# A change to a kernel

A Trainium2 kernel in Tile. Each change is traced through the code before it is run; then its result is given, and at the end why.

## The inputs

From the reference program:

~~~python
D_MODEL = 1024
BATCH = 1
SEQ = 1024
DEPTH = 1
GRID_W = 64
CTX_LEN = 256
H_A = 8
KV_A = 2
G_A = H_A // KV_A
DH_A = 64
WINDOW = 128
BLOCK = 128
BAND = BLOCK + 2 * WINDOW
H_B = 8
NOPE_B = 64
ROPE_B = 32
V_B = 64
Q_RANK = 384
KV_RANK = 256
MLA_SCALE = (NOPE_B + ROPE_B) ** -0.5
W_QA = H_A * DH_A
W_KA = KV_A * DH_A
W_VA = KV_A * DH_A
IN_WIDTHS = (W_QA, W_KA, W_VA, Q_RANK, KV_RANK, ROPE_B)
IN_DIM = sum(IN_WIDTHS)
SPLIT_POINTS = tuple(int(v) for v in np.cumsum(IN_WIDTHS)[:-1])
MIX_DIM = H_A * DH_A + H_B * V_B
N_EXPERTS = 16
CAP_FACTOR = 2
D_FF = 512
ROPE_BASE = 10000.0
EPS = 1e-6
CHUNK = 64
GDN_HEADS = 4
GDN_DK = 128
GDN_DV = 128
GDN_CONV = 4
ATT_HEADS = 8
ATT_DH = 64
ATT_BAND = 9
REL_CLIP = 128
D_FF_2 = 2816
FFN_CONV = 3
KEY_A = GDN_HEADS * GDN_DK
VAL_A = GDN_HEADS * GDN_DV
WIDTH_B = ATT_HEADS * ATT_DH
IN_SIZES = (KEY_A, KEY_A, VAL_A, VAL_A, GDN_HEADS, GDN_HEADS,
            WIDTH_B, WIDTH_B, WIDTH_B, D_MODEL, D_MODEL)
D_IN = sum(IN_SIZES)
def setup_inputs(seed=0):
    out = dict(first_inputs(seed))
    for name, value in second_inputs(seed + 1).items():
        if name != "x":
            out[name + "_2"] = value
    return out
def setup_inputs(seed=0):
    import zlib
    import numpy as np
    out = dict(_drawn_inputs(seed))
    spreads = {}
    factors = {'ctx': 2.696,
     'b_mod': 6.66,
     'norm_attn': 8.0,
     'norm_ffn': 6.896,
     'sink': 8.0,
     'q_norm': 8.0,
     'kv_norm': 8.0,
     'w_q_up': 2.856,
     'norm_mix_w_2': 4.714,
     'gdn_norm_w_2': 7.558,
     'norm_ffn_w_2': 13.36,
     'conv_ffn_b_2': 14.256,
     'norm_final_w_2': 7.48,
     'rel_bias_2': 3.419}
    for name, (base, spread) in spreads.items():
        noise = np.random.default_rng([zlib.crc32(name.encode()), seed]).standard_normal(out[name].shape)
        drawn = base * np.exp(spread * noise) if base else spread * noise
        out[name] = __import__('jax').numpy.asarray(drawn.astype(out[name].dtype))
    for name, factor in factors.items():
        out[name] = (out[name] * factor).astype(out[name].dtype)
    return out
~~~

## The kernel

This version passes the check below. Parts that the changes do not touch are left out, as marked.

~~~python
import numpy as np
from contextlib import ExitStack
import concourse.bass as bass
import concourse.tile as tile
from concourse import mybir
F32 = mybir.dt.float32
F32R = mybir.dt.float32r
I32 = mybir.dt.int32
U32 = mybir.dt.uint32
AF = mybir.ActivationFunctionType
ALU = mybir.AluOpType
AX = mybir.AxisListType
# ... lines 13 to 15 left out
COLS = {}
# ... lines 17 to 25 left out
class Build:
    def __init__(self, tc, nc, I, out, dbg=None, upto=99):
        self.tc, self.nc, self.I, self.out = tc, nc, I, out
# ... lines 29 to 36 left out
        for _ in range(n):
            self.mm(ps, src[:, :128], src[:, :512], True, True)
    def col(self, name, j=0, n=1):
        o, _ = COLS[name]
# ... lines 41 to 64 left out
        for _ in range(3):
# ... lines 66 to 86 left out
    def consts(self, es):
        nc, tc, I = self.nc, self.tc, self.I
# ... lines 89 to 91 left out
        self.sm = es.enter_context(tc.tile_pool(name="small", bufs=2))
        self.pb = es.enter_context(tc.tile_pool(name="psbig", bufs=2, space=PSUM))
        self.ps = es.enter_context(tc.tile_pool(name="psone", bufs=1, space=PSUM))
# ... lines 95 to 101 left out
    def pt(self, i):
        return self.ps.tile([128, 512], F32, name=f"t{i}")
    def pa(self, lo=0, hi=4):
        self.rot += 1
        return self.pt(lo + self.rot % (hi - lo))
    pq = pa
    def mod_slab(self, pool, s, ps, bufs):
        nc, I = self.nc, self.I
        for hf in range(2):
# ... lines 111 to 133 left out
        pt = self.pa()
# ... lines 135 to 141 left out
    def norm1(self, xp):
        nc, tc, I = self.nc, self.tc, self.I
# ... lines 144 to 150 left out
        A = cp.tile([128, 8, 2], F32, name="A_a")
# ... lines 152 to 203 left out
    def pool(self, name, side="left", **kw):
        return self.tc.tile_pool(name=name, bufs=1, side=side, reuse_waits="tile", **kw)
# ... lines 206 to 216 left out
                raw = pool.tile([128, rk, n], F32, name=tag + "raw", bufs=rawbufs)
# ... lines 218 to 226 left out
    def phase_win(self):
        nc, tc, I = self.nc, self.tc, self.I
        exst, xp = self.opool("xst", "right")
# ... lines 230 to 249 left out
        with self.pool("t0") as st:
# ... lines 251 to 256 left out
            def gemm_t0(g):
# ... lines 258 to 273 left out
                if g:
                    kr = s[:, :, 256:288]
                    t1 = self.sm.tile([128, 2, 32], F32, name="kt1", bufs=1)
                    t2 = self.sm.tile([128, 2, 32], F32, name="kt2", bufs=1)
# ... lines 278 to 389 left out
    def fm_rope(self, st, w, c0, fin, table, half, scale=1.0):
        ps = self.big()
        self.gemm_fm(ps, w, c0, self.h)
        self.rope(st, ps, table, half, fin, scale=scale)
    def rope(self, st, ps, table, half, fin, scale=1.0):
        nc = self.nc
        mask = [(i + half if (i % (2 * half)) < half else i - half) for i in range(32)]
        for hf in range(2):
# ... lines 398 to 406 left out
        nc, tc, I = self.nc, self.tc, self.I
# ... lines 408 to 440 left out
        return dict(b=b, k0=k0, nb=nb, P=[], nm=sm.tile([128, 8], F32, name="nm"),
                    sm=sm.tile([128, 8], F32, name="mmx4"))
    def win_scores(self, wa, u, h, qs, ks, kl, identr, mask, ones, sink):
        nc = self.nc
        b, k0, nb, nm, sm = u["b"], u["k0"], u["nb"], u["nm"], u["sm"]
# ... lines 446 to 473 left out
    def win_pv(self, wa, u):
# ... lines 475 to 479 left out
        def turn(i, g):
# ... lines 481 to 504 left out
    def phase_up(self):
        nc, tc, I = self.nc, self.tc, self.I
# ... lines 507 to 511 left out
        with self.pool("up") as up:
            e2, u2 = self.opool("up2")
# ... lines 514 to 516 left out
            for hf in range(2):
                for k in range(3):
                    s = slice(hf * 512, (hf + 1) * 512)
                    self.split(qhi[:, k, s], qlo[:, k, s], self.cqT[:, k, s], lo_eng="pool" if k == 2 else "dve")
            wq = self.wq
            ropeB = u2.tile([128, 2, 1024], F32, name="ropeB")
            rst = u2.tile([128, 4, 512], F32, name="rst")
            nc.gpsimd.dma_start(ropeB, I["ropeB"].rearrange("p (a b) -> p a b", a=2))
            for i, m in enumerate((4, 5, 0, 1, 2, 3)):
                ps = self.big()
                self.gemm_fm(ps, wq, m * 128, (qhi, qlo), half_outer=i < 2)
                if m < 4:
                    nc.scalar.copy(self.qn[:, m], ps)
# ... lines 530 to 532 left out
            for k in range(2):
                raw = u2.tile([128, 1024], F32, name="wuraw", bufs=2)
                nc.sync.dma_start(raw, I["w_kv_up"][k * 128:(k + 1) * 128])
                self.split(*wk[k], raw)
            e2.close()
# ... lines 538 to 541 left out
            for m in range(4):
                ps = self.big()
                self.gemm_fm(ps, wk, m * 128, (khi, klo))
                nc.scalar.copy(self.kn[:, m, 0:1024], ps)
                p2 = self.pa()
                for k in range(2):
                    self.acc3(p2[:, :256], (wk[k][0][:, m * 128:(m + 1) * 128], wk[k][1][:, m * 128:(m + 1) * 128]),
                              (khi[:, k, 1024:1280], klo[:, k, 1024:1280]), k, k == 1)
                nc.vector.tensor_copy(self.kn[:, m, 1024:1280], p2[:, :256])
# ... lines 551 to 553 left out
            for t in range(10):
                if t < 8:
                    next(self.first)
                    next(self.first)
                ps = self.pa(0, 2)
# ... lines 559 to 561 left out
                nc.scalar.copy(self.Vb[:, t], ps)
# ... lines 563 to 570 left out
    def mla_init_k(self, s, w):
# ... lines 572 to 575 left out
        if w:
            nc.vector.tensor_sub(K[s, 1, 1][0:32], self.krT, K[s, 1, 0][0:32].bitcast(F32))
            nc.scalar.copy(K[s, 0, 1][64:96], K[s, 1, 1][0:32].bitcast(F32))
        else:
            nc.scalar.copy(K[s, 1, 0][0:32], self.krT)
            nc.scalar.copy(K[s, 0, 0][64:96], self.krT)
    def mla_init_q(self, s, w):
        self.zero(self.Q[s, 1, w][32:64])
    def mla_prep_k(self, p, w):
        nc, K, Q, M = self.nc, self.K, self.Q, self.M
        for e in range(2):
# ... lines 587 to 590 left out
            else:
                nc.scalar.copy(K[p % 2, e, 0][r], self.kn[r, p])
    def mla_prep_q(self, s, w):
        nc, K, Q, M = self.nc, self.K, self.Q, self.M
        p, hf = s // 2, s % 2
        cs = slice(hf * 512, (hf + 1) * 512)
        for e in range(2):
# ... lines 598 to 605 left out
            else:
                if e and s >= 3:
                    self.zero(q[32:33])
                nc.scalar.copy(q[r], self.qn[r, p, cs])
                (nc.gpsimd if s > 1 else nc.vector).tensor_copy(q[d], self.qrh[rr, h // 4, cs].bitcast(F32))
    def mla_row_max(self, s):
        nc, K, Q, M = self.nc, self.K, self.Q, self.M
        p = s // 2
        pt = self.pt(2 + s % 2)
        for qb in range(4):
            r = self.sm.tile([128, 8], F32, name="mm", bufs=4)
            for e in range(2):
                nr = 128 if e else 96
                for a in range(2):
# ... lines 620 to 628 left out
                    yield
        yield
        for qb in range(4):
            self.tp(pt[:, qb * 128:(qb + 1) * 128], M[qb])
        for e in range(2):
            m = slice(32, 33) if e else slice(96, 97)
            nc.scalar.copy(Q[s % 3, e, 0][m], pt[m])
            nc.vector.tensor_sub(Q[s % 3, e, 1][m], pt[m], Q[s % 3, e, 0][m].bitcast(F32))
        yield
    def mla_early(self):
# ... lines 639 to 655 left out
        self.first = self.mla_row_max(0)
    def phase_mla(self):
        nc, K, Q = self.nc, self.K, self.Q
        self.sc_mla = 96 ** -0.5
        with self.pool("ml") as ml:
# ... lines 661 to 663 left out
            for t, n, nm in ((Q, 512, "Q"), (K, 1280, "K")):
                for s in range(3 if t is Q else 2):
                    for e in range(2):
                        for w in range(2):
                            if (s, e, w) not in t:
                                t[s, e, w] = ml.tile([128, n], F32R, name=f"{nm}{s}{e}{w}")
            for _ in self.first:
                pass
# ... lines 672 to 678 left out
            order = self.tc.manual_schedule(engines={mybir.EngineType.PE})
            order.__enter__()
            for s in range(8):
                u = dict(p=s // 2, hf=s % 2, po=self.pt(2 + s % 2), P={}, acc=[None, None])
                gen = self.mla_row_max(s + 1) if s < 7 else iter(())
                for kt in range(10):
                    if s == 6 and kt == 1:
                        h, l = (self.uo.tile([128, 4, n], F32R, name=nm) for nm, n in (("qn", 1024), ("kn", 1280)))
                        h, l = (v.rearrange("p a b -> p (a b)") for v in (h, l))
                        self.w_o0 = []
                    if s == 6 and kt > 1:
# ... lines 690 to 694 left out
                        self.w_o0.append((h[:, c], l[:, c]))
# ... lines 696 to 699 left out
                    for e in range(2):
                        self.mla_scores(ml, K, Q, u, s, kt, e)
                        next(gen, None)
# ... lines 703 to 714 left out
            order.__exit__(None, None, None)
    def mla_scores(self, ml, K, Q, u, s, kt, e):
        nc = self.nc
        nr = 128 if e else 97
        ps = self.pa(0, 2)
# ... lines 720 to 722 left out
        for a, (k, q) in enumerate(((kh, qh), (kl, qh), (kh, ql))):
# ... lines 724 to 738 left out
    def mla_out(self, u, ones, rc):
# ... lines 740 to 744 left out
        nc.vector.tensor_mul(self.oT[:, 4 + u["p"], u["hf"] * 512:(u["hf"] + 1) * 512], u["po"], rc)
    def load_row(self, dst, src):
        self.nc.gpsimd.dma_start(dst, src.to_broadcast([128, 1024]))
    def phase_wout(self):
        nc, tc, I = self.nc, self.tc, self.I
        self.xacc = self.dp.tile([1024, 1024], F32, name="xacc")
        self.h2d = self.dp.tile([1024, 1024], F32, name="h2d")
        with self.pool("wo") as wo:
            h = [self.uo.tile([128, 2, 1024], F32R, name=nm).rearrange("p a (b c) -> p (a b) c", c=512)
                 for nm in ("qrh", "qrl")]
            l = self.vb.tile([128, 10, 512], F32R, name="Vb")
            W = [self.w_o0, [(h[k // 4][:, k % 4], l[:, k]) for k in range(8)]]
            for k in range(8):
                raw = wo.tile([128, 512], F32, name="woraw", bufs=7)
                nc.sync.dma_start(raw, I["w_out"][1, k * 128:(k + 1) * 128, :])
                self.split(*W[1][k], raw, lo_eng="pool" if k % 3 == 2 else "dve")
            ga, sh, af = [wo.tile([128, 1024], F32, name=f"mb{i}") for i in range(3)]
            for i, t in enumerate((ga, sh, af, self.gf)):
                nc.sync.dma_start(t, self.modd[:, i * 1024:(i + 1) * 1024].to_broadcast([128, 1024]))
            nfb = wo.tile([128, 1024], F32, name="xn", bufs=2)
            nc.sync.dma_start(nfb, I["norm_ffn"].to_broadcast([128, 1024]))
            nc.vector.scalar_tensor_tensor(af, af, 1.0, nfb, op0=ALU.add, op1=ALU.mult)
            wr = wo.tile([128, 8, 16], F32, name="wr")
            nc.sync.dma_start(wr, I["w_router"].rearrange("(a p) n -> p a n", p=128))
            wrs = wo.tile([128, 8, 32], F32R, name="wrs")
# ... lines 770 to 772 left out
            for t in range(8):
                H.append(self.wout_tile(wo, W, t, ga, sh, af))
                if t in (2, 4, 6):
                    self.logits(wo, H[:2], t - 2, wrs)
# ... lines 777 to 779 left out
            for i in range(2):
                self.logits(wo, H[i:i + 1], 6 + i, wrs)
            self.router_softmax(3, 4)
    def wout_tile(self, wo, W, t, ga, sh, af):
        nc, I = self.nc, self.I
        oh = wo.tile([128, 8, 128], F32R, name="oh", bufs=2)
        ol = wo.tile([128, 8, 128], F32R, name="ol", bufs=2)
        self.split(oh, ol, self.oT[:, :, t * 128:(t + 1) * 128], lo_eng="dve" if t else "pool")
        x = wo.tile([128, 1024], F32, name="x", bufs=2)
        (nc.gpsimd if t > 1 else nc.sync).dma_start(x, I["x"][t * 128:(t + 1) * 128, :])
        ss = self.sm.tile([128, 8], F32, name="ssx")[:, :2]
        xn = wo.tile([128, 1024], F32, name="xn", bufs=2)
        h2 = wo.tile([128, 1024], F32, name="h2", bufs=3)
        for n in range(2):
            ps = self.pa(0, 2)
# ... lines 795 to 809 left out
    def logits(self, wo, h2, t, wr):
# ... lines 811 to 813 left out
        nf = 4 // nt
        w = nt * 128
        for f0 in range(0, 8, nf):
            pt = self.big()[:, :512]
            for f in range(nf):
# ... lines 819 to 821 left out
            th = wo.tile([128, 512], F32R, name="th", bufs=2)
            tl = wo.tile([128, 512], F32R, name="tl", bufs=2)
            self.split(th, tl, pt)
            for f in range(nf):
# ... lines 826 to 829 left out
        lg = wo.tile([32, 256], F32, name="lg", bufs=2)[:, :w]
# ... lines 831 to 870 left out
    def phase_router(self):
        nc, tc, I = self.nc, self.tc, self.I
# ... lines 873 to 876 left out
        with self.pool("rt", "right") as rt:
            wk = [rt.tile([48, 512], F32, name=f"wk{i}") for i in range(2)]
            for a0 in range(0, 4, 2):
                pt = self.pa(0, 2)
# ... lines 881 to 894 left out
            pt = self.pa()
# ... lines 896 to 901 left out
            pj = self.pa()
# ... lines 903 to 905 left out
            B = rt.tile([128, 2, 16], F32, name="B")
            nc.vector.tensor_copy(B, pj[:, :32].rearrange("p (a b) -> p a b", a=2))
            sel = rt.tile([128, 16], F32, name="selm")
            nc.vector.tensor_tensor(sel, T[:, 0, :16], B[:, 0], op=ALU.is_ge)
            nc.vector.tensor_max(val, T[:, 0, :16], B[:, 0])
            nc.vector.tensor_sub(T[:, 1, :16], T[:, 1, :16], B[:, 1])
            nc.vector.tensor_mul(T[:, 1, :16], T[:, 1, :16], sel)
            nc.vector.tensor_add(idx, T[:, 1, :16], B[:, 1])
    def phase_moe(self):
        nc, tc, I = self.nc, self.tc, self.I
        with self.pool("mo") as mo:
# ... lines 917 to 938 left out
            def gate_up(e, x, kk, pgu):
                xh, xl = x
                for ps, nm in zip(pgu, ("w_gate", "w_up")):
                    w = first.pop((e, nm, kk), None) or gu_slab(e, nm, kk)
                    for a in range(4):
                        k = kk * 4 + a
# ... lines 945 to 960 left out
            def down(e, z):
                zh, zl = z
                py = self.big()
                for kk in range(2):
                    w = slab(I["w_down"][e, kk * 256:(kk + 1) * 256, :], 2, 1024, False)
                    for a in range(2):
                        k = kk * 2 + a
# ... lines 968 to 978 left out
            def gu_slab(e, nm, kk):
                on_pool = nm == "w_up" if e > 1 else e == 0 or (nm, kk) == ("w_gate", 0)
                return slab(I[nm][e, kk * 512:(kk + 1) * 512, :], 4, 512, on_pool)
            first = {}
            with tc.manual_schedule(engines={mybir.EngineType.Pool, mybir.EngineType.Activation}):
                for kk in range(2):
                    for nm in ("w_gate", "w_up"):
                        first[0, nm, kk] = gu_slab(0, nm, kk)
                first[1, "w_gate", 0] = gu_slab(1, "w_gate", 0)
                XG = {e: gather(e) for e in range(2)}
                X = {0: xprep(0)}
            with tc.manual_schedule(engines={mybir.EngineType.Pool}):
                Z, Y, zs = {}, {}, None
                for e in range(16):
# ... lines 993 to 998 left out
                    if e:
                        zs = zprep(Z[e - 1])
                    gate_up(e, X[e], 1, pgu)
                    Z[e] = act(pgu)
# ... lines 1003 to 1007 left out
                scatter(15, down(15, zprep(Z[15])))
    def norm2_load(self, xp, t):
        x = xp.tile([128, 1024], F32, name="x", bufs=4)
        self.nc.sync.dma_start(x, self.xacc[t * 128:(t + 1) * 128, :])
        return x
    def norm2_tile(self, xp, x, nf, nm, t):
        nc, sm = self.nc, self.sm
        hi, lo = self.h
        xn = xp.tile([128, 1024], F32, name="xn", bufs=3)
        jk = xp.tile([128, 1024], F32, name="jk", bufs=1)
        ss = sm.tile([128, 8], F32, name="ss2")
        (nc.vector if t < 2 else nc.gpsimd).tensor_mul(xn, x, nf)
# ... lines 1020 to 1027 left out
        nc.vector.scalar_tensor_tensor(xn, xn, r[:, 1:2], nm, op0=ALU.mult, op1=ALU.mult)
        s = slice(t * 128, (t + 1) * 128)
        for f in range(0, 8, 4):
            ps = self.pa(2, 4)
# ... lines 1032 to 1034 left out
    def phase2_win(self):
        nc, tc, I = self.nc, self.tc, self.I
# ... lines 1037 to 1048 left out
        with self.pool("w2") as wp:
# ... lines 1050 to 1054 left out
            def post(wp, m, a):
                p3 = []
                for hf in range(2):
                    pt = self.pa()
                    for c in range(4):
                        self.tp(pt[:, c * 128:(c + 1) * 128], a[:, (hf * 4 + c) * 128:(hf * 4 + c + 1) * 128])
                    p3.append(pt.rearrange("p (c f) -> p c f", c=4))
                tk = wp.tile([128, 8, 128], F32, name="tk", bufs=2)
                if m < 8:
                    for hf in range(2):
                        nc.scalar.activation(tk[:, hf * 4:hf * 4 + 4], p3[hf], AF.Square)
# ... lines 1066 to 1070 left out
                    for hf in range(2):
                        c = slice(hf * 4, hf * 4 + 4)
                        nc.vector.tensor_tensor(tk[:, c], p3[hf], rs[:, c, None].to_broadcast([128, 4, 128]), op=ALU.mult)
                else:
                    for hf in range(2):
                        nc.scalar.copy(tk[:, hf * 4:hf * 4 + 4], p3[hf])
                spill(tk, m // 4, m % 4)
            def tok_gemm(sl, w, t):
                ps = self.pa(0, 2)
# ... lines 1080 to 1082 left out
                if sl == 0:
                    nc.scalar.copy(self.bg[:, t], ps[:, 0:8])
# ... lines 1085 to 1097 left out
            with self.pool("xst2", "right") as xp:
                nf = xp.tile([128, 1024], F32, name="nf")
                nm = xp.tile([128, 1024], F32, name="nm")
                nc.sync.dma_start(nf, I["norm_final"].to_broadcast([128, 1024]))
                nc.sync.dma_start(nm, I["norm_mix"].to_broadcast([128, 1024]))
                with tc.high_priority():
                    w = load(I["w2b"][0], 344)
                X = [self.norm2_load(xp, t) for t in range(2)]
                for t in range(9):
                    if t < 2:
                        self.warm(X[t], 3)
                        with tc.high_priority():
                            self.norm2_tile(xp, X[t], nf, nm, t)
                    elif t < 8:
                        self.norm2_tile(xp, self.norm2_load(xp, t), nf, nm, t)
# ... lines 1113 to 1148 left out
            with self.pool("inv") as ip:
                gen = self.gdn_invert(ip)
                for sl in range(1, 3):
                    w = load(I["w2b"][sl], 344)
                    for t in range(8):
                        for _ in range(3):
                            next(gen, None)
                        tok_gemm(sl, w, t)
                for _ in gen:
                    pass
# ... lines 1159 to 1161 left out
        with self.pool("w3", "right") as wp:
            with self.pool("gd2") as gp:
                gdn = self.gdn_all(gp)
                for sl in range(10, 16):
                    for m in self.gate_slab(wp, sl):
                        for _ in range(6):
                            next(gdn, None)
                for _ in gdn:
                    pass
            self.ebpr, bp = self.opool("bpair")
            self.pair = {i: self.band_pair(bp, i) for i in range(2)}
            self.bpair = bp
            for sl in range(16, 18):
                for m in self.gate_slab(wp, sl):
                    pass
    def gate_slab(self, wp, sl):
        nc = self.nc
        w = self.load_w(wp, self.I["w2a"][sl], 256, tag="w", rawbufs=3, bufs=6)
        for mm in range(2):
            yield mm
# ... lines 1182 to 1186 left out
    def gdn_all(self, gp):
        L = {}
        def run(c):
            for x in self.gdn_solve(gp, c):
                L[c] = x
                yield
        yield from run(0)
        tail = None
        for c in range(8):
            nx = run(c + 1) if c < 7 else iter(())
            step = self.gdn_step(gp, c, L[c])
            for i in range(4):
                next(step)
                next(nx, None)
                if i == 1 and tail:
                    next(tail)
                yield
            tail = step
            yield from nx
        next(tail)
    def gdn_prep(self, gp):
        nc, tc, I = self.nc, self.tc, self.I
# ... lines 1209 to 1226 left out
        ps = self.pa()
# ... lines 1228 to 1235 left out
        self.S = None
    def gdn_local(self, gp, c):
        nc, I = self.nc, self.I
# ... lines 1239 to 1241 left out
        for w in range(2):
            pt = self.pa()
            for h in range(4):
                self.tp(pt[:, h * 128:(h + 1) * 128], qk[:, 1 - w, h * 128:(h + 1) * 128])
            nc.scalar.copy(gx[:, w], pt.rearrange("p (h i) -> p h i", h=4))
# ... lines 1247 to 1249 left out
        pd = self.pa()
# ... lines 1251 to 1266 left out
    def gdn_invert(self, gp):
# ... lines 1268 to 1274 left out
        yield
        for j in range(30, -1, -1):
# ... lines 1277 to 1280 left out
            yield
        nc.gpsimd.dma_start(self.rd, R)
        yield
    def gdn_solve(self, gp, c):
# ... lines 1285 to 1295 left out
        yield L
        for l in range(2):
# ... lines 1298 to 1301 left out
            nc.scalar.copy(T, pT)
            yield L
# ... lines 1304 to 1307 left out
            Z = gp.tile([128, 512], F32, name="Z", bufs=1)
            nc.scalar.copy(Z, pz)
            yield L
            pr = self.pg()
            for h in range(4):
                hs = slice(h * 128, (h + 1) * 128)
                self.mm(pr[:, hs], Z[:, hs], R[:, h], True, True)
# ... lines 1315 to 1318 left out
            yield L
    def gdn_step(self, gp, c, L):
        nc, I = self.nc, self.I
        gx, qk, R = L["gx"], L["qk"], L["R"]
        def b3(t):
# ... lines 1324 to 1327 left out
        if c:
            p1 = self.pg()
            for h in range(4):
                self.mm(p1[:, h * 128:(h + 1) * 128], gx[:, 0, h], self.S[:, h], True, True)
            r = gp.tile([128, 4, 128], F32, name="r", bufs=1)
            for h in range(4):
                nc.vector.scalar_tensor_tensor(r[:, h], p1[:, h * 128:(h + 1) * 128], self.ngam[:, c, h:h + 1],
                                               v[:, h], op0=ALU.mult, op1=ALU.add)
            p4 = self.pg()
            for h in range(4):
                self.mm(p4[:, h * 128:(h + 1) * 128], gx[:, 1, h], self.S[:, h], True, True)
            o1 = gp.tile([128, 4, 128], F32, name="o1", bufs=1)
            nc.vector.tensor_tensor(o1, h3(p4), b3(self.gam), op=ALU.mult)
        else:
            r = v
        yield
        p2 = self.pg()
        for h in range(4):
            self.mm(p2[:, h * 128:(h + 1) * 128], R[:, h], r[:, h], True, True)
        u = gp.tile([128, 4, 128], F32, name="u", bufs=1)
        nc.vector.tensor_tensor(u, h3(p2), b3(self.beta), op=ALU.mult)
        yield
        if c < 7:
            kd = gp.tile([128, 4, 128], F32, name="kd", bufs=1)
            nc.gpsimd.tensor_tensor(kd, h3(qk[:, 0]), b3(self.kdf), op=ALU.mult)
            p5 = self.pg()
            for h in range(4):
                self.mm(p5[:, h * 128:(h + 1) * 128], kd[:, h], u[:, h], True, True)
            Sn = gp.tile([128, 4, 128], F32, name="S", bufs=2)
            if c:
                for h in range(4):
                    nc.vector.scalar_tensor_tensor(Sn[:, h], self.S[:, h], self.gl[:, c, h:h + 1],
                                                   p5[:, h * 128:(h + 1) * 128], op0=ALU.mult, op1=ALU.add)
            else:
                nc.vector.tensor_copy(Sn, h3(p5))
            self.S = Sn
# ... lines 1364 to 1371 left out
        yield
# ... lines 1373 to 1379 left out
        yield
        pt = self.pg()
# ... lines 1382 to 1385 left out
        nc.scalar.activation(oT, h3(pt), AF.Copy, scale=self.col("gdn_norm"))
        nc.gpsimd.dma_start(self.oad[:, :, cs].rearrange("h p t -> p h t"), oT)
        yield
    def pg(self):
        return self.pa(2, 4)
    def band_prep(self, bp):
        nc, I = self.nc, self.I
# ... lines 1393 to 1411 left out
    def band_pair(self, bp, m):
# ... lines 1413 to 1419 left out
        for e in range(2):
# ... lines 1421 to 1426 left out
            copy = nc.scalar.copy if m < 2 else nc.gpsimd.tensor_copy
            eng = nc.vector if m < 2 else nc.gpsimd
            copy(ks[:, e], T[1, e])
            copy(qs[:, e], T[0, e])
            eng.tensor_sub(kl[:, e], T[1, e], ks[:, e].bitcast(F32))
            eng.tensor_sub(qs[o, e], T[0, e][o], qs[o, e].bitcast(F32))
        copy(bh, self.tz[:, 2 * m:2 * m + 2])
        eng.tensor_sub(bl, self.tz[:, 2 * m:2 * m + 2], bh.bitcast(F32))
        return qs, ks, kl, bh, bl
    def band_scores(self, bp, m, b, pre):
# ... lines 1437 to 1445 left out
        for e in range(2):
# ... lines 1447 to 1468 left out
            P.append(p)
        return m, b, k0, nk, P
    def band_pv(self, bp, m, b, k0, nk, P):
# ... lines 1472 to 1476 left out
        while i < nk:
            n2 = min(2, nk - i)
            pt = self.pa(0, 2)
            for kk in range(n2):
                for e in range(2):
                    c = kk * 256 + e * 128
                    self.tp(pt[:, c:c + 128], P[e][:, (i + kk) * 128:(i + kk + 1) * 128])
            PT = bp.tile([128, 512], F32, name="bPT", bufs=3)
            nc.scalar.copy(PT[:, :n2 * 256], pt[:, :n2 * 256])
            for kk in range(n2):
                kt = (k0 // 128) + i + kk
                for e in range(2):
                    c = kk * 256 + e * 128
                    h = 2 * m + e
                    self.mm(po[e * 64:(e + 1) * 64], self.vb2[:, kt, h * 64:(h + 1) * 64], PT[:, c:c + 128],
                            i + kk == 0, i + kk == nk - 1)
# ... lines 1493 to 1495 left out
    def phase2_mix(self):
        nc, tc, I = self.nc, self.tc, self.I
# ... lines 1498 to 1500 left out
        with self.pool("gd") as gp:
            pre = self.pair
            pend = None
            for m in range(4):
                for b in range(8):
# ... lines 1506 to 1516 left out
                    if m == 2 and b == 2:
                        self.w_b0 = [self.load_w(br, I[nm][0], 256, ks=4, kb=4, tag="wa", rawbufs=1, bufs=2)
                                     for nm in ("w_ba", "w_bb")]
# ... lines 1520 to 1524 left out
                    if m == 3:
                        next(part, None)
            self.band_pv(gp, *pend)
    def branch_a(self):
        for m in range(2):
            for hf in range(2):
                s = slice(hf * 512, (hf + 1) * 512)
                c = slice(m * 128, (m + 1) * 128)
                ps = self.pt(2)
                for k, w in enumerate(self.w_b0[0]):
                    self.acc3(ps, (w[0][:, c], w[1][:, c]), (self.oa[0][:, k, s], self.oa[1][:, k, s]), k, k == 3)
                self.nc.vector.tensor_mul(self.sg0[m][:, s], ps, self.sg0[m][:, s])
                yield
    def phase2_branch(self):
# ... lines 1539 to 1544 stand in the diff
            for mm in range(2):
                m = sl * 2 + mm
                sg = [self.sg0[m]] if sl == 0 else []
                for a in range(len(sg), 2):
                    t = self.b3.tile([128, 1024], F32, name="sg", bufs=4)
                    nc.sync.dma_start(t, self.sgd[a * 8 + m])
                    sg.append(t)
                for a, act in enumerate((self.oa, self.ob)):
                    if sl == 0 and a == 0:
                        continue
                    ps = self.big()
                    self.gemm_fm(ps, wab[a], mm * 128, act)
                    nc.vector.tensor_mul(sg[a], ps, sg[a])
                nc.vector.tensor_add(sg[0], sg[0], sg[1])
                for hf in range(2):
                    self.split(self.mix[hf][0][:, m], self.mix[hf][1][:, m], sg[0][:, hf * 512:(hf + 1) * 512])
    def prod(self, ps, A, B):
        for k in range(4):
            c = slice(k * 128, (k + 1) * 128)
            self.acc3(ps, [v[:, c] for v in A], [v[:, k] for v in B], k, k == 3)
        return ps
    def phase2_wout(self):
        nc, tc, I = self.nc, self.tc, self.I
        B = self.B = {nm: [self.hp.tile([128, 4, 512], F32R, name=f"B{nm}{w}") for w in "hl"]
                      for nm in ("11", "21", "t1", "t2")}
        xs = [self.xp.tile([128, 1024], F32, name=f"xs{t}") for t in range(8)]
# ... lines 1571 to 1583 stand in the diff
            xn = XN[t]
            nc.scalar.activation(xn, xs[t], AF.Square, accum_out=ss)
            rs = self.rsqrt(ss, 1.0 / 1024)
            nc.vector.scalar_tensor_tensor(xn, xs[t], rs, nm, op0=ALU.mult, op1=ALU.mult)
            nc.gpsimd.dma_start(self.xsd[t * 128:(t + 1) * 128, :], xs[t])
        def put(op, i, src):
            ps = self.pa(2, 4)
            for f in range(4):
                self.tp(ps[:, f * 128:(f + 1) * 128], src[:, f * 128:(f + 1) * 128])
            s = slice(i * 128, (i + 1) * 128)
            self.split(B[op][0][:, :, s], B[op][1][:, :, s], ps.rearrange("p (a b) -> p a b", a=4))
        def post(t):
            normed(t)
            x = XN[t]
            if t < 4:
                put("11", t, x[:, :512])
# ... lines 1600 to 1612 stand in the diff
            A = [wo.tile([128, 512], F32R, name=f"wa{w}", bufs=6) for w in ("hi", "lo")]
            self.split(*A, raw)
# ... lines 1615 to 1623 stand in the diff
                    s = slice(i * 128, (i + 1) * 128)
                    mh, ml = self.mix[hf]
                    for k in range(8):
                        self.acc3(ps[:, :256], (mh[:, k, s], ml[:, k, s]), W[k], k, k == 7)
                    cs = slice(n * 256, (n + 1) * 256)
                    nc.vector.tensor_add(xs[t][:, cs], xs[t][:, cs], ps[:, :256])
                    if n == 3 and hf == 1:
                        post(t)
                if hf == 1 and n < 2:
                    post(2 * n)
                    post(2 * n + 1)
            if hf == 0:
# ... lines 1636 to 1666 stand in the diff
                return raw.rearrange("p (a n) -> p a n", a=4)
            def op(src):
                A = [fp.tile([128, 512], F32R, name=f"A{w}", bufs=8) for w in "hl"]
                self.split(*A, src)
                return A
            fp.tile([128, 1024], F32, name="cacc", bufs=3)
            for w in "hl":
                fp.tile([128, 512], F32R, name=f"A{w}", bufs=8)
            fp.tile([128, 512], F32, name="S", bufs=3)
            def conv(x, m):
                t = fp.tile([128, 1024], F32, name="cacc", bufs=3)
                nc.scalar.activation(t, x, AF.Identity, scale=self.col("conv_f", 88 + m), bias=self.col("conv_fb", m))
                for tap in range(1, 3):
                    nc.vector.scalar_tensor_tensor(t[:, tap:], x[:, :1024 - tap],
# ... lines 1681 to 1687 stand in the diff
                nc.gpsimd.tensor_sub(S[1], S[0], raw[:, 0])
                if j > 1:
                    p1 = self.prod(self.pa(), op(raw[:, 0]), B["11"])
                else:
                    p1, p2 = self.ff0[j]
# ... lines 1693 to 1725 stand in the diff
                self.load_row(nf, I["norm_final2"])
                for bt in range(2):
                    big = [self.big(), self.big()]
                    one = [self.pa() for i in range(4)]
                    banks = [[v[:, :512], v[:, 512:]] for v in big] + [one[:2], one[2:]]
                    for i in range(4):
                        t = bt * 4 + i
# ... lines 1733 to 1746 stand in the diff
                            self.acc3(banks[i][n], [v[:, s] for v in Z[kk]], W[kk][n], kp * 2 + kk, kp * 2 + kk == 21)
                        if kp < 10:
                            for kk in range(2):
                                for i in range(4):
                                    for n in range(2):
                                        part(i, n, kk)
                            continue
                        for i in range(4):
                            t = bt * 4 + i
                            x = xt[t]
                            ss = self.sm.tile([128, 8], F32, name="ssx")
                            y = dn.tile([128, 1024], F32, name="y", bufs=3)
                            for n in range(2):
                                for kk in range(2):
                                    part(i, n, kk)
# ... lines 1762 to 1764 left out
                            self.phase2_final(x, nf, t, y, ss)
    def phase2_final(self, x, nf, t, y, ss):
# ... lines 1767 to 1769 left out
        if t in (4, 6):
            nc.scalar.activation(y, x, AF.Copy, scale=rs)
            nc.gpsimd.tensor_mul(y, y, nf)
            nc.sync.dma_start(self.out[t * 128:(t + 1) * 128, :], y)
        else:
            for n in range(2):
                cs = slice(n * 512, (n + 1) * 512)
                nc.vector.scalar_tensor_tensor(y[:, cs], x[:, cs], rs, nf[:, cs], op0=ALU.mult, op1=ALU.mult)
                nc.sync.dma_start(self.out[t * 128:(t + 1) * 128, cs], y[:, cs])
    def build(self):
        nc, tc, I = self.nc, self.tc, self.I
        pool = self.opool
        with ExitStack() as es:
# ... lines 1783 to 1790 left out
            ewp.close()
            ehp.close()
# ... lines 1793 to 1796 left out
            def mods():
                for s in (1, 2):
                    yield from self.mod_slab(md, s, self.pt(2), 4)
            self.phase_window(mods())
            emd.close()
            self.eq.close()
            self.ev.close()
# ... lines 1804 to 1806 left out
            self.e1.close()
            self.dbg("oT", self.oT)
            self.emk.close()
# ... lines 1810 to 1812 left out
            eu.close()
            evb.close()
            er.close()
# ... lines 1816 to 1818 left out
            em.close()
            ek.close()
# ... lines 1821 to 1823 left out
            eh.close()
            for nm in ("bg", "qkvz"):
                self.dbg(nm, getattr(self, nm))
            er, self.br = pool("br", "right")
            self.phase2_mix()
            self.dbg("oad", self.oad)
            self.ebpr.close()
            self.epre.close()
            eb.close()
            em, self.mp = pool("mp")
            e2, self.b2 = pool("b2")
            e3, self.b3 = pool("b3")
            self.phase2_branch()
            e3.close()
            er.close()
# ... lines 1839 to 1848 stand in the diff
            ef.close()
def prepare(inputs):
    g = {k: np.asarray(v) for k, v in inputs.items()}
    f32 = np.float32
    def colmat(v, n):
        return np.ascontiguousarray(v.reshape(n, 128).T)
    A = {}
    A["x"] = g["x"][0]
    A["ctx"] = g["ctx"][0]
    A["ident"] = np.eye(128, dtype=f32)
    parts = [colmat(g["norm_attn"][0], 8), colmat(g["norm_ffn"][0], 8), colmat(g["q_norm"][0], 3),
# ... lines 1860 to 1873 left out
    def table(nf):
        inv = np.power(f32(10000.0), -np.arange(nf, dtype=f32) / f32(nf)).astype(f32)
# ... lines 1876 to 1897 left out
    wo = g["w_out"][0]
    wo = np.concatenate([wo[:512].reshape(2, 4, 64, 1024).transpose(1, 0, 2, 3).reshape(512, 1024), wo[512:]], 0)
    A["w_out"] = np.stack([wo[:, :512], wo[:, 512:]])
# ... lines 1901 to 1907 left out
    A["norm_ffn2"] = g["norm_ffn_w_2"]
    A["norm_final"] = g["norm_final"][None]
# ... lines 1910 to 1922 left out
    for nm, k in (("w_ba", "w_branch_a_2"), ("w_bb", "w_branch_b_2")):
        A[nm] = g[k][0].reshape(512, 4, 256).transpose(1, 0, 2)
    wo = g["w_out_2"][0]
    A["w_out2"] = wo.reshape(1024, 4, 256).transpose(1, 0, 2)
# ... lines 1927 to 1935 left out
    I = {k: nc.dram_tensor("in_" + k, v.shape, mybir.dt.from_np(v.dtype), kind="ExternalInput").ap()
         for k, v in arrays.items()}
# ... lines 1938 to 1942 left out
~~~

## The check

Each version is built for the chip and then run in the instruction-level simulator with its race detector on. The run must end, and the outputs must be finite and agree with the reference within bounds. A version can fail by a data race, a semaphore race, a deadlock, NaN or inf, wrong values, a read of memory that it has not written, or a refusal by the build. The simulator fills memory that was never written with NaN and refuses most reads of bytes that still belong to an earlier tile. Tile gives a tile its slot at its first write; tiles of one tag take their slots in the order in which the code first writes them, while other ready work may be reordered; a deadlock over slots is found when the kernel is built.

## Change 1, to the kernel above

~~~diff
--- before.py
+++ after.py
@@ -1539,6 +1539,9 @@
         nc, tc, I = self.nc, self.tc, self.I
         self.mix = [[self.mp.tile([128, 8, 512], F32R, name=f"m{w}{hf}") for w in "hl"] for hf in range(2)]
         b2 = self.b2
+        self.rows2 = [b2.tile([128, 1024], F32, name=f"row{i}") for i in range(2)]
+        for t, nm in zip(self.rows2, ("norm_final", "norm_ffn2")):
+            self.load_row(t, I[nm])
         for sl in range(4):
             wab = self.w_b0 if sl == 0 else [
                 self.load_w(b2, I[nm][sl], 256, ks=4, kb=2, tag="wa", rawbufs=2, bufs=6) for nm in ("w_ba", "w_bb")]
@@ -1571,13 +1574,10 @@
         self.xsd = self.dp.tile([1024, 1024], F32, name="xsd")
         for t in range(8):
             nc.sync.dma_start(xs[t], self.xacc[t * 128:(t + 1) * 128, :])
-        wo, b3 = self.b2, self.b3
-        nf = b3.tile([128, 1024], F32, name="row")
-        self.load_row(nf, I["norm_final"])
+        wo = self.b2
+        nf, nm = self.rows2
         for t in range(8):
             nc.vector.scalar_tensor_tensor(xs[t], xs[t], self.r1[:, t:t + 1], nf, op0=ALU.mult, op1=ALU.mult)
-        nm = b3.tile([128, 1024], F32, name="row")
-        self.load_row(nm, I["norm_ffn2"])
         XN = []
         def normed(t):
             ss = self.sm.tile([128, 8], F32, name="ssx")[:, :1]
@@ -1600,13 +1600,11 @@
                 put("21", t, x[:, 512:])
                 return
             y = XN[t - 4]
-            t2 = b3.tile([128, 512], F32, name="t2", bufs=2)
-            nc.vector.tensor_sub(y[:, :512], x[:, :512], y[:, :512])
-            nc.vector.tensor_sub(t2, x[:, 512:], y[:, :512])
-            put("t1", t - 4, y[:, :512])
-            put("t2", t - 4, t2)
-            nc.gpsimd.tensor_sub(x[:, :512], x[:, 512:], x[:, :512])
-            nc.gpsimd.tensor_sub(y[:, 512:], y[:, 512:], t2)
+            t2 = T2[t] = self.xp.tile([128, 1024], F32, name=f"xs{t - 4}")[:, :512]
+            nc.gpsimd.tensor_sub(y[:, :512], x[:, :512], y[:, :512])
+            nc.gpsimd.tensor_sub(t2, x[:, 512:], y[:, :512])
+            nc.vector.tensor_sub(x[:, :512], x[:, 512:], x[:, :512])
+        T2 = {}
         def early(j, b):
             raw = wo.tile([128, 512], F32, name="waraw", bufs=2)
             nc.sync.dma_start(raw, I["w_up2"][j, :, b * 512:(b + 1) * 512])
@@ -1615,9 +1613,13 @@
             return A
         def load(src):
             return self.load_w(wo, src, 256, ks=8, kb=2, tag="wa", rawbufs=2, bufs=6)
+        order = self.order = tc.manual_schedule(engines={mybir.EngineType.PE})
         for hf in range(2):
             for n in range(4):
                 W = load(I["w_out2"][n])
+                if hf and n == 3:
+                    E = {(j, b): early(j, b) for j in range(2) for b in range(2)}
+                    order.__enter__()
                 for i in range(4):
                     t = hf * 4 + i
                     ps = self.pa(0, 2)
@@ -1636,31 +1638,31 @@
                 for w in "hl":
                     v = self.mp.tile([128, 4, 1024], F32, name=f"m{w}0")
                     XN += [v[:, i] for i in range(4)]
-        E = {(j, b): early(j, b) for b in range(2) for j in range(2)}
         ab = [self.big() for _ in range(2)]
-        self.ff0 = [[self.prod(ab[j][:, b * 512:(b + 1) * 512], E[j, b], B[nm]) for b, nm in enumerate(("11", "21"))]
-                    for j in range(2)]
+        self.ff0 = [[], []]
+        for i in range(4):
+            j, b = i // 2, i % 2
+            self.ff0[j].append(self.prod(ab[j][:, b * 512:(b + 1) * 512], E[j, b], B["21" if b else "11"]))
+            put("t1", i, XN[i][:, :512])
+            put("t2", i, T2[4 + i])
+            nc.gpsimd.tensor_sub(XN[i][:, 512:], XN[i][:, 512:], T2[4 + i])
         def late(op, slot, srcs):
             v = self.mp.tile([128, 8, 512], F32R, name=slot)
             B[op] = v[:, :4], v[:, 4:]
             for i, src in enumerate(srcs):
                 put(op, i, src)
-        late("t3", "mh1", [XN[4 + i][:, :512] for i in range(4)])
-        late("t4", "ml1", [XN[i][:, 512:] for i in range(4)])
-        late("22", "mh0", [XN[4 + i][:, 512:] for i in range(4)])
+        self.late = [lambda: late("t3", "mh1", [XN[4 + i][:, :512] for i in range(4)]),
+                     lambda: late("t4", "ml1", [XN[i][:, 512:] for i in range(4)]),
+                     lambda: late("22", "mh0", [XN[4 + i][:, 512:] for i in range(4)])]
     def phase2_ffn(self):
         nc, tc, I = self.nc, self.tc, self.I
         B = self.B
         self.zd = self.dp.tile([22, 128, 1024], F32, name="zd")
         xt = {}
         with self.pool("ff") as fp:
-            work = self.mp.tile([128, 4, 1024], F32, name="ml0")
-            self.turn = 0
-            def gu():
-                self.turn += 1
-                return work[:, self.turn % 2]
+            work = []
             def half(i):
-                return work[:, 2 + i // 2, i % 2 * 512:i % 2 * 512 + 512]
+                return work[0][:, 2 + i // 2, i % 2 * 512:i % 2 * 512 + 512]
             def raw_of(src, a=4):
                 raw = fp.tile([128, 2048], F32, name="raw", bufs=2)
                 nc.sync.dma_start(raw.rearrange("p (a n) -> p a n", a=a), src)
@@ -1681,7 +1683,7 @@
                                                    self.col("conv_f", (2 - tap) * 44 + m), t[:, tap:],
                                                    op0=ALU.mult, op1=ALU.add)
                 return t
-            for j in range(22):
+            def pair(j):
                 raw = raw_of(I["w_up2"][j].rearrange("p (b n) -> p b n", b=4))
                 S = [fp.tile([128, 512], F32, name="S", bufs=3) for _ in range(3)]
                 nc.gpsimd.tensor_add(S[0], raw[:, 2], raw[:, 3])
@@ -1693,33 +1695,50 @@
                 s = self.fa.tile([128, 512], F32, name="s", bufs=2)
                 nc.scalar.copy(s, p1)
                 p6 = self.prod(self.pa(), op(S[1]), B["t2"])
-                u2 = half(0)
-                nc.vector.tensor_add(u2, p6, s)
+                yield
                 p5 = self.prod(self.pa(), op(S[0]), B["t1"])
-                c5 = half(1)
-                nc.scalar.copy(c5, p5)
+                yield
                 if j > 1:
                     p2 = self.prod(self.pa(), op(raw[:, 1]), B["21"])
-                g, u = gu(), gu()
-                nc.vector.tensor_add(g[:, :512], p2, s)
                 nc.gpsimd.tensor_sub(S[2], raw[:, 0], raw[:, 2])
+                if j:
+                    evac1(s, p6, p5, p2)
                 p7 = self.prod(self.pa(), op(S[2]), B["t3"])
-                u3 = half(2)
-                nc.vector.tensor_add(u3, p7, u2)
+                yield
+                if not j:
+                    work.append(self.mp.tile([128, 4, 1024], F32, name="ml0"))
+                    evac1(s, p6, p5, p2)
                 S4 = fp.tile([128, 512], F32, name="S", bufs=3)
                 nc.gpsimd.tensor_sub(S4, raw[:, 1], S[1])
+                u3 = half(2)
+                nc.vector.tensor_add(u3, p7, half(0))
                 u4 = half(3)
-                nc.gpsimd.tensor_add(u4, u2, c5)
+                nc.gpsimd.tensor_add(u4, half(0), half(1))
+                g, u = work[0][:, 0], work[0][:, 1]
                 p3 = self.prod(self.pa(), op(S4), B["22"])
                 nc.vector.tensor_add(g[:, 512:], p3, u4)
                 tg = conv(g, j)
                 p4 = self.prod(self.pa(), op(raw[:, 3]), B["t4"])
-                nc.gpsimd.tensor_add(u[:, 512:], u3, c5)
+                nc.gpsimd.tensor_add(u[:, 512:], u3, half(1))
                 nc.vector.tensor_add(u[:, :512], p4, u3)
                 tu = conv(u, j + 22)
                 nc.scalar.activation(tg, tg, AF.Silu)
                 nc.gpsimd.tensor_mul(tg, tg, tu)
                 nc.gpsimd.dma_start(self.zd[j], tg)
+            def evac1(s, p6, p5, p2):
+                nc.vector.tensor_add(half(0), p6, s)
+                nc.scalar.copy(half(1), p5)
+                nc.vector.tensor_add(work[0][:, 0, :512], p2, s)
+            first = pair(0)
+            for late in self.late:
+                next(first)
+                late()
+            for _ in first:
+                pass
+            self.order.__exit__(None, None, None)
+            for j in range(1, 22):
+                for _ in pair(j):
+                    pass
             self.eh.close()
             with self.pool("dn", "right") as dn:
                 nf = dn.tile([128, 1024], F32, name="nf")
@@ -1733,14 +1752,13 @@
                         xt[t] = dn.tile([128, 1024], F32, name="xt", bufs=8)
                         nc.sync.dma_start(xt[t], self.xsd[t * 128:(t + 1) * 128, :])
                     for kp in range(11):
-                        z = gu()
+                        z = [self.fa.tile([128, 512], F32, name="s", bufs=2) for _ in range(2)]
                         for kk in range(2):
-                            nc.sync.dma_start(z[:, kk * 512:(kk + 1) * 512],
-                                              self.zd[kp * 2 + kk, :, bt * 512:(bt + 1) * 512])
+                            nc.sync.dma_start(z[kk], self.zd[kp * 2 + kk, :, bt * 512:(bt + 1) * 512])
                         raw = raw_of(I["w_down2"][kp * 256:(kp + 1) * 256, :].rearrange("(a p) n -> p a n", p=128), 2)
                         Z, W = [], []
                         for kk in range(2):
-                            Z.append(op(z[:, kk * 512:(kk + 1) * 512]))
+                            Z.append(op(z[kk]))
                             W.append([op(raw[:, kk * 2 + n]) for n in range(2)])
                         def part(i, n, kk):
                             s = slice(i * 128, (i + 1) * 128)
@@ -1839,10 +1857,8 @@
             ef, self.fa = pool("fa", "right")
             self.eh, self.hp = pool("hp3", "right")
             ex, self.xp = pool("xp", "right")
-            e3, self.b3 = pool("b4")
             self.phase2_wout()
             ex.close()
-            e3.close()
             e2.close()
             self.phase2_ffn()
             em.close()
~~~

### Trace

1. Hunks in order.
 - Branch: `rows2`, two [128,1024] F32 tiles `row0`/`row1` in `b2`, loaded by a Pool-queue DMA.
 - Wout start: `nf, nm` come from `rows2`; pool `b4` and its tag `row` go.
 - `post(t)` for t>=4: the subtractions change engine, `t2` becomes a second tile of tags `xs0`..`xs3`, and the puts "t1"/"t2" leave.
 - `early` is called before the matmuls of hf=1, n=3, and a PE manual order opens there.
 - `ff0` is built in a loop with the puts "t1"/"t2" between; the three `late` calls become lambdas.
 - FFN: `work` (tag `ml0`) is created late, and `pair(j)` is a generator with three yields. `evac1` is new; pair 0 interleaves with the late calls, then the order closes.
 - Down loop: `z` uses tag `s` of `fa`.
 - Build: `b4` is gone.

2. Rows. Who writes them, and do they live long enough? `self.load_row(t, I[nm])` writes each before `nf, nm = self.rows2` reads it. `b2` stays open until `e2.close()`, which follows `phase2_wout`. The names match the old loads: `norm_final` to nf, `norm_ffn2` to nm. The branch phase grows by 2 x 4096 = 8192 bytes per partition. Its total cannot be formed, because `br`, `oa` and `ob` are allocated in left-out lines. This stays a small open risk of a space refusal.

3. `T2` slots. Is `xs0` free when post(4) first writes its second tile? xs[0] is last read by `nc.gpsimd.dma_start(self.xsd[...], xs[t])` in post(0), which runs after hf=1, n=0. xs[1] follows in the same turn, and xs[2], xs[3] after n=1. At n=3 the adds touch only xs[4..7]. The new xs0 therefore waits only on earlier work, and `ex.close()` comes after the last read of T2[7]. No fault here.

4. Arithmetic of post(4). The old code had y0 = x0 - y0, t2 = x1 - y0, x0 = x1 - x0, then y1 = y1 - t2. The new code does the first three alike and the fourth in the `ff0` loop, before `late("t4")` reads `XN[i][:, 512:]`. The values match. The Pool operands are all in SBUF, which is legal.

5. E against the order. `wahi`/`walo` have 6 slots. W of n=3 holds 4, and E wants 4, so the last two E tiles wait for W's matmuls at n=3. In PE order those matmuls stand ahead of the products that use E. Their evacuation is a DVE add, and DVE is not under the manual order. The split of E[1,0] can wait without blocking PE. Keys are written (0,0),(0,1),(1,0),(1,1) and consumed in the same order. Closed.

6. The `ff0` loop. `ab` takes both `psbig` buffers. The puts "t1" and "t2" use t2/t3, and each is drained by its own `self.split` into B, which has its own tiles in `hp`. Nothing there waits on later code.

7. The memory chain in `mp`. XN is built as `for w in "hl"` with tiles `mh0`, then `ml0`. So XN[0..3] sit in `mh0` and XN[4..7] in `ml0`. Late "t3" writes `mh1` from XN[4+i][:, :512]. Late "t4" writes `ml1` from XN[i][:, 512:]. Late "22" writes `mh0` from XN[4+i][:, 512:]. "22" may overwrite `mh0` since "t4" precedes it. `work` reuses `ml0`, so its first write waits for all the transposes of "22". (`mp` is opened by the left-out `opool`; one buffer per tag is assumed, as the same-tag reuse and the sibling `pool` helper indicate.)

8. PSUM during pair 0. What is live when the late puts run? Let rot be R before pair(0) starts. p1 and p2 come from `ff0` in big buffers, so they take no turn of rot.
 - Segment 1: `p6 = self.prod(self.pa(), op(S[1]), B["t2"])` has rot R+1. Yield.
 - late "t3": 4 puts with `self.pa(2, 4)`, rot R+2..R+5.
 - Segment 2: p5, rot R+6. Yield.
 - late "t4": R+7..R+10.
 - Segment 3: `if j: evac1(...)` is skipped for j=0; p7 has rot R+11. Yield.
 - late "22": R+12..R+15.
 - Segment 4: `work.append(...)`, evac1, then `nc.vector.tensor_add(u3, p7, half(0))`.

9. The banks. `pa()` gives t[rot % 4]. With a = (R+1) % 4, p6 is in t[a], p5 in t[(a+5) % 4] = t[a+1], and p7 in t[(a+10) % 4] = t[a+2], indices mod 4. The `pa(2, 4)` puts alternate between t2 and t3, so four in a row use each tag twice.
 - a=0: p6 t0, p5 t1, p7 t2.
 - a=1: t1, t2, t3.
 - a=2: t2, t3, t0.
 - a=3: t3, t0, t1.
 In every row at least one of the three sits in t2 or t3. Could some R escape? Avoiding it needs three different tags within {t0, t1}, which is impossible, so R need not be counted.

10. Can that bank be released before the puts need it? The only reader of p6 is `nc.vector.tensor_add(half(0), p6, s)`. The only reader of p5 is `nc.scalar.copy(half(1), p5)`. p7's only reader is the u3 addition. All write into `work[0]` or read `half(0)` from it. The first write of `work` needs `ml0` free, hence the "22" transposes of XN[4..7]. These need t2 and t3. Take a=0: "22" wants t2; t2 waits for u3 = p7 + half(0); half(0) waits for `ml0`; `ml0` waits for "22". The ring closes. For a=2 the ring starts earlier: late "t3" already wants t2, held by p6.

11. Does a reordering break the ring? Each `psone` tag has `bufs=1`, and tiles of a tag are first written in code order, so the put's tile cannot go ahead of p7. The other edges are data dependences and slot reuse. Freedom on DVE, ACT or Pool does not help, and the PE order only adds edges. The old code allocated `work` before any of p6, p5 and p7 and drained each product without a late put between, so it had no such ring.

12. Remaining places. For j>=1, evac1 stands after p2 and before p7, so p6, p5 and p2 drain normally. The S tiles keep the write order S0, S1, S2, S4 over 3 slots; S4 takes S0's slot after `op(S[0])`. In the down loop `z` takes two [128,512] tiles of tag `s`, the same shape as before, each filled by its DMA before `op(z[kk])`. The single `g`,`u` pair is reused each j, and its readers are ordered by tile tracking. Nothing further is found.

13. Weighing. The ring of steps 8 to 11 holds for every value of rot and every schedule, and it is met when slots are assigned at build. The 8 KiB growth in the branch phase is only a possibility. The forecast is a deadlock over slots, between PSUM tags t2/t3 and the `ml0` buffer.

Verdict before the run: it deadlocks (chance of passing: 4 in 100).

### Result

The version deadlocked.

~~~text
DeadlockException: Deadlock detected!
Tile ml0_18647 (needed by I-18650, InstTensorTensor from kernel.py::1731) is waiting for a slot of tag 'ml0' (without tag= or offset=, a tile's tag is its name) of pool 'mp' (bufs=1); all of that tag's slots are held by ml0_17666.
Tile S_18918 (needed by I-18919, InstTensorTensor from kernel.py::1712) is waiting for a slot of tag 'S' (without tag= or offset=, a tile's tag is its name) of pool 'ff' (bufs=3); all of that tag's slots are held by S_18822, S_18823, S_18824.
Tile Ah_18828 (needed by I-18830, InstTensorCopy from kernel.py::45) is waiting for a slot of tag 'Ah' (without tag= or offset=, a tile's tag is its name) of pool 'ff' (bufs=8); all of that tag's slots are held by Ah_18602, Ah_18656, Ah_18678, Ah_18714, Ah_18731, Ah_18752, Ah_18773, Ah_18795.
Tile t2_18579 (needed by I-18580, InstMatmult from kernel.py::34) is waiting for a slot of tag 't2' (without tag= or offset=, a tile's tag is its name) of pool 'psone' (bufs=1); all of that tag's slots are held by t2_18554.
Tile raw_19120 (needed by I-19121, InstDMACopy from kernel.py::1668) is waiting for a slot of tag 'raw' (without tag= or offset=, a tile's tag is its name) of pool 'ff' (bufs=2); all of that tag's slots are held by raw_18820, raw_18970.
If the tiles on a line above must be live at the same time, raise bufs= for their tag or give some of them another tag.
  line 1955, in kernel: with tile.TileContext(nc) as tc:
~~~

## Trying a fix

Step 10 found it. Line 1731 is evac1's `half(0)` addition, waiting with ml0_18647 for ml0_17666; t2_18579, the tile of a late transpose, waits for t2_18554, which fits p6 at a=2. p6, p5 and p7 of pair 0 need drains outside `ml0`.

~~~diff
--- before.py
+++ after.py
@@ -1661,7 +1661,7 @@
         xt = {}
         with self.pool("ff") as fp:
-            work = []
+            work, mid = [], []
             def half(i):
-                return work[0][:, 2 + i // 2, i % 2 * 512:i % 2 * 512 + 512]
+                return mid[i // 2][:, i % 2 * 512:i % 2 * 512 + 512]
             def raw_of(src, a=4):
                 raw = fp.tile([128, 2048], F32, name="raw", bufs=2)
@@ -1685,4 +1685,8 @@
                 return t
             def pair(j):
+                if j:
+                    mid[:] = [work[0][:, 2], work[0][:, 3]]
+                else:
+                    mid[:] = [fp.tile([128, 1024], F32, name="cacc", bufs=3) for _ in range(2)]
                 raw = raw_of(I["w_up2"][j].rearrange("p (b n) -> p b n", b=4))
                 S = [fp.tile([128, 512], F32, name="S", bufs=3) for _ in range(3)]
@@ -1696,6 +1700,8 @@
                 nc.scalar.copy(s, p1)
                 p6 = self.prod(self.pa(), op(S[1]), B["t2"])
+                nc.vector.tensor_add(half(0), p6, s)
                 yield
                 p5 = self.prod(self.pa(), op(S[0]), B["t1"])
+                nc.scalar.copy(half(1), p5)
                 yield
                 if j > 1:
@@ -1703,14 +1709,14 @@
                 nc.gpsimd.tensor_sub(S[2], raw[:, 0], raw[:, 2])
                 if j:
-                    evac1(s, p6, p5, p2)
+                    evac1(s, p2)
                 p7 = self.prod(self.pa(), op(S[2]), B["t3"])
+                u3 = half(2)
+                nc.vector.tensor_add(u3, p7, half(0))
                 yield
                 if not j:
                     work.append(self.mp.tile([128, 4, 1024], F32, name="ml0"))
-                    evac1(s, p6, p5, p2)
+                    evac1(s, p2)
                 S4 = fp.tile([128, 512], F32, name="S", bufs=3)
                 nc.gpsimd.tensor_sub(S4, raw[:, 1], S[1])
-                u3 = half(2)
-                nc.vector.tensor_add(u3, p7, half(0))
                 u4 = half(3)
                 nc.gpsimd.tensor_add(u4, half(0), half(1))
@@ -1726,7 +1732,5 @@
                 nc.gpsimd.tensor_mul(tg, tg, tu)
                 nc.gpsimd.dma_start(self.zd[j], tg)
-            def evac1(s, p6, p5, p2):
-                nc.vector.tensor_add(half(0), p6, s)
-                nc.scalar.copy(half(1), p5)
+            def evac1(s, p2):
                 nc.vector.tensor_add(work[0][:, 0, :512], p2, s)
             first = pair(0)
~~~

Each psone product of pair 0 now drains into a `cacc` tile before its yield, so no late put waits for `ml0`; p2 stays in its big buffer. Pair 0 writes four `cacc` tiles over three slots, and the fourth, tu, takes the first after its last read at half(1), which u already needs. No space is added. A hidden second slot ring, or a fault past the build, is the remaining risk. Chance of passing: 85 in 100.

The patched version passed the check.

The patch cures the fault for the check, unproven on a chip, and keeps the interleaving. It gives up `cacc` room: pair 0's tu waits for the first slot. `self.pt(0)`, `self.pt(1)` and p1's region would serve too, so "need drains outside" is too strong. "Line 1731" is the p2 addition, not `half(0)`; `t2_18554` is p5 at a=1. "Each psone product": p3 and p4 drain later, into `work`.

## Why change 1 failed

The rule is that a tag's single slot stays held until the tile's last access, here its last reader, has run. It comes from `bufs=1` in the code and from the message. A drain must therefore not write into a buffer that a later user of the same bank has to free. Before the change, `work` was allocated after the late calls, and each product was drained with no late put pending.

On a chip. The build stops while the instructions are being ordered, so no program exists and nothing reaches a chip.

The trace in hindsight. Steps 8 to 11 decided it: three products one bank apart modulo 4, with `late("22")` as the reader that must free `ml0`. Recounting gives the same table for all four values of a. The message fits a=1: a put takes seven numbers, and a product takes sixteen after its bank tile (two operand tiles, two split instructions, twelve matmuls). Counting back from `ml0_18647` puts p7 at 18601, the puts of "t4" at 18572, 18579, 18586 and 18593, and p5 at 18554. The counts per put and per product rest on bodies that are left out; `Ah_18602`, the number after p7's bank tile, bears them out. Step 10 works through a=0 and a=2, but the ring is the same. Step 7 assumed one buffer for the `mp` tag, and the message confirms `bufs=1` for `ml0`. Step 5 rested on the left-out body of `load_w` for its count of four tiles. The space doubt of step 2 is settled by the patched version, which keeps `rows2` and builds.

To carry over. When a change interleaves products with other users of a rotating PSUM tag and delays their evacuation, list for each product the bank, its reader and the buffer that reader writes. Then check that no later user of that bank, and nothing that waits for one, must run first to free that buffer.
